# A change to a kernel

A Trainium2 kernel in raw Bass. Each change is traced through the code before it is run; then its result is given, and at the end why.

## The inputs

From the reference program:

~~~python
D_MODEL = 2048
BATCH = 1
SEQ = 512
DEPTH = 1
DEC_BATCH = 1
DEC_SEQ = 32
PAST_LEN = 512
CHUNK = 64
MIX_WIDTH = D_MODEL
A_DK = 64
A_DV = 2 * A_DK
A_HEADS = (MIX_WIDTH // 2) // A_DV
B_DH = 64
B_HEADS = (MIX_WIDTH // 2) // B_DH
B_KV_HEADS = B_HEADS // 4
B_GROUP = B_HEADS // B_KV_HEADS
WINDOW = 128
WINDOW_CHUNKS = WINDOW // CHUNK
D_FF = ((11 * D_MODEL // 4) + 127) // 128 * 128
CONV_W = 3
Q_BLOCK = 128
EPS = 1e-6
NEG = -1e30
A_QW = A_HEADS * 2 * A_DK
A_KW = A_HEADS * 2 * A_DK
A_VW = A_HEADS * A_DV
B_QW = B_HEADS * B_DH
B_KW = B_KV_HEADS * B_DH
B_VW = B_KV_HEADS * B_DH
IN_WIDTH = A_QW + A_KW + A_VW + B_QW + B_KW + B_VW
IN_SPLITS = [A_QW, A_QW + A_KW, A_QW + A_KW + A_VW, A_QW + A_KW + A_VW + B_QW,
             A_QW + A_KW + A_VW + B_QW + B_KW]
kernel_name = 'hybrid_diffattn_sinkswa_convffn_stream'
~~~

The reference program's inputs, by name, type and shape:

~~~text
x_prompt: float32 [1, 512, 2048]
x_sample: float32 [1, 32, 2048]
cache_a_k: float32 [1, 1, 512, 8, 128]
cache_a_v: float32 [1, 1, 512, 8, 128]
cache_b_k: float32 [1, 1, 128, 4, 64]
cache_b_v: float32 [1, 1, 128, 4, 64]
state_conv: float32 [1, 1, 2, 11264]
c_prompt: float32 [1, 2048]
c_sample: float32 [1, 2048]
w_mod: float32 [1, 2048, 12288]
b_mod: float32 [1, 12288]
g_attn: float32 [1, 2048]
w_in: float32 [1, 2048, 4608]
lambda_q1: float32 [1, 64]
lambda_k1: float32 [1, 64]
lambda_q2: float32 [1, 64]
lambda_k2: float32 [1, 64]
subln_g: float32 [1, 128]
sinks: float32 [1, 16]
w_out: float32 [1, 2048, 2048]
g_ffn: float32 [1, 2048]
w_up: float32 [1, 2048, 11264]
conv_w: float32 [1, 3, 11264]
conv_b: float32 [1, 11264]
w_down: float32 [1, 5632, 2048]
g_final: float32 [2048]
~~~

## The kernel

This version passes the check below. Parts that the changes do not touch are left out, as marked.

~~~python
from contextlib import ExitStack
import concourse.bass as bass
from concourse import mybir
F32 = mybir.dt.float32
F32R = mybir.dt.float32r
ALU = mybir.AluOpType
ACT = mybir.ActivationFunctionType
P = 128
D = 2048
KT = D // P
TP, TS = 512, 32
T = TP + TS
QT = TP // P
H0 = T // 2
HALF = [(0, H0), (H0, T - H0)]
PIECES = [[(0, H0, 0)], [(H0, TP - H0, 0), (TP, TS, 1)]]
BLK = 8
CW = BLK * P
NR = 4
NW = 4
PAST = 512
CHUNK = 64
A_HEADS, A_DK, A_DV = 8, 64, 128
B_HEADS, B_DH, B_GROUP = 16, 64, 4
SCALE = A_DK ** -0.5
A_QW = A_HEADS * 2 * A_DK
DFF = 5632
FT = DFF // P
GRP = 4
NG = FT // GRP
EPS = 1e-6
LAMBDA_INIT = 0.2
NEG_LARGE = -2.0 ** 110
LOWEST = -3.0e38
ZSLABS = 36
ZH = 2 * ZSLABS
OH = 2 * KT
MOD_EARLY = 32
MOD_TILES = 96
SH_A, SC_A, GT_A, SH_F, SC_F, GT_F = range(0, MOD_TILES, KT)
LG = 512
LGT = LG // P
LK = CW // LG
LPG = KT // LK
EG = 512
EGT = EG // P
E_GROUPS = MOD_EARLY // EGT
EK = CW // EG
EPG = KT // EK
EC = E_GROUPS * EPG
TAB = 640
def slope_a(h):
    return 2.0 ** (-8.0 * (h + 1) / A_HEADS)
def slope_b(h):
    return 2.0 ** (-8.0 * (h + 1) / B_HEADS)
SLABS = [(x, h) for h in range(A_HEADS) for x in "qkv"]
# ... lines 57 to 59 left out
SLAB_OF = {x: s for s, x in enumerate(SLABS)}
def kv_of(qi):
    return qi if qi < A_HEADS else A_HEADS + (qi - A_HEADS) // 4
TURNS = [(h, i) for h in range(A_HEADS) for i in range(6)]
TURNS += [(A_HEADS + u, i) for u in range(8) for i in range(4)]
def is_a(t):
    return TURNS[t][0] < A_HEADS
def has_out(t):
    return not (is_a(t) and TURNS[t][1] == 4)
# ... lines 69 to 89 left out
SLOTS = make_slots()
TAIL = len(SLOTS) - 6
TAIL_SPLITS = [range(0, 4), range(4, 8), range(8, 11), range(11, 14), range(14, 15), range(15, 16)]
# ... lines 93 to 129 left out
OUTS = [t for t in range(len(TURNS)) if has_out(t)]
OUT_COUNT = {t: n + 1 for n, t in enumerate(OUTS)}
OUT_A = {t: n + 1 for n, t in enumerate([t for t in OUTS if is_a(t)])}
OUT_B = {t: n + 1 for n, t in enumerate([t for t in OUTS if not is_a(t)])}
def scored_ahead(t):
    return is_a(t) or TURNS[t][1] > 0
def next_ahead(k):
    t = SLOTS[k + 1][3] if k + 1 < len(SLOTS) else None
    return t if t is not None and scored_ahead(t) else None
def prev_out(k, back):
    t = SLOTS[k - back][3] if k >= back else None
    return t if t is not None and has_out(t) else None
X_AT = 8
SUM_AT = X_AT + KT + 4
W_AT = 62
# ... lines 145 to 147 left out
LSUM = 2
LATE_AT = [2 + n * 48 // LATE1 for n in range(LATE1)] + [ZH + 1 + n * 28 // LATE2 for n in range(LATE2)]
SUM_OF = {LATE_AT[LPG * g + LPG - 1] + 2 + t: (g, LSUM * t)
          for g in range((LATE1 + LATE2) // LPG) for t in range(LGT // LSUM)}
assert len(SUM_OF) == (LATE1 + LATE2) // LPG * LGT // LSUM and max(SUM_OF) < ZH + OH
SCALE_AT = max(h for h, (g, t) in SUM_OF.items() if MOD_EARLY + LGT * g + t < SC_F + KT)
def late_of(hf, part, parts):
    if hf is None:
        return [], []
    c = [n for n, h in enumerate(LATE_AT) if h == hf]
    if parts == 1:
        return c[:1], c[1:]
    return (c[:1] if part == 0 else c[1:] if part == 1 else []), []
def early_tile(g):
    return (SC_A if g % 2 else SH_A) + EGT * (g // 2)
STREAM = [("e", _e) for _e in range(W_AT)] + [("w", 0), ("w", 1)] + [("e", _e) for _e in range(W_AT, EC)]
# ... lines 164 to 170 left out
HEAD = 4 * GRP
HEAD_LATE = {}
for _j in range(GRP):
    for _q in range(2):
        HEAD_LATE[_j, _q] = [LATE1 + LATE2 + 4 * _j + 2 * _q + _i for _i in range(2)]
STREAM += [("w", FC0 + _n) for _n in range(4)]
for _j in range(GRP):
    for _q in range(2):
        if _j:
            STREAM.append(("w", FC0 + 4 * _j + 2 + _q))
        STREAM += [("mod", _n) for _n in HEAD_LATE[_j, _q]]
    if _j + 1 < GRP:
        STREAM += [("w", FC0 + 4 * _j + 4), ("w", FC0 + 4 * _j + 5)]
RAW_OF = {x: r for r, x in enumerate(STREAM)}
def chunk_dmas(c):
    if c < ZH:
        x, qi = SLABS[c // 2]
        return 2 if x == "q" and qi >= A_HEADS else 1
    return 4 if c < FC0 and c % 2 else 1
LOADED = {}
_count = [0] * NR
for _r, _x in enumerate(STREAM):
    _count[_r % NR] += 16 * (chunk_dmas(_x[1]) if _x[0] == "w" else 1)
    LOADED[_x] = _count[_r % NR]
FFN_RAW = list(_count)
SC0 = FC0
assert len(STREAM) % NR == FC0 % NR == EC % NR == HEAD % NR == 0
LOOP_CHUNKS = 2 * GRP * 6
LAST_DOWN = 4 * GRP + LOOP_CHUNKS * (NG - 1) // 2
ROW_COUNTS = [2 * KT, MOD_TILES, 3 * KT] + [2 * FT] * 6
def build(nc, A, O):
    w_in, w_out, w_mod = A["w_in"][0], A["w_out"][0], A["w_mod"][0]
    w_up, w_down = A["w_up"][0], A["w_down"][0]
    scratch = nc.dram_tensor("x_transposed", (KT, P, T), F32, kind="Internal").ap()
    ctx = ExitStack()
    with ctx:
        def on(stack, name, shape, dt=F32):
            return stack.enter_context(nc.sbuf_tensor(name, shape, dt))
        def sem(name):
            return ctx.enter_context(nc.semaphore(name))
# ... lines 211 to 222 left out
        CT, BT, GT, CONV_W, CONV_B, STATE = 0, 1, 2, 3, 6, 7
        early = ExitStack()
        x_nat = [on(early, f"x_nat{i}", [P, D]) for i in range(QT + 1)]
        early.close()
        y_nat = on(early, "y_nat", [P, QT + 1, D])
        early.close()
        x_hi = on(ctx, "x_hi", [P, KT, T + 2], F32R)
        x_lo = on(ctx, "x_lo", [P, KT, T + 2], F32R)
        shift = slice(T, T + 2)
        st0 = ExitStack()
        xT = on(st0, "xT", [P, KT, T])
        n0_sq = [on(st0, f"n0_sq{i}", [P, T]) for i in range(2)]
        n0_acc, n0_rstd = on(st0, "n0_acc", [P, T]), on(st0, "n0_rstd", [P, T])
        lam = [on(st0, f"lambda{i}", [P, A_DK]) for i in range(4)]
        mod_rows = [on(st0, f"mod_rows{i}", [2, EG]) for i in range(2)]
        rows = on(st0, "rows", [P, 9, P])
        st0.close()
        st1 = ExitStack()
        zq = [on(st1, f"zq{i}", [P, T]) for i in range(2)]
        zk = [on(st1, f"zk{i}", [P, T]) for i in range(2)]
        zv = on(st1, "zv", [P, T])
        v_nat = [on(st1, f"v_nat{i}", [P, 5 * P]) for i in range(2)]
        k_nat = on(st1, "k_nat", [P, 5 * P])
        past_k = on(st1, "past_k", [P, 4 * P])
        past_v = on(st1, "past_v", [P, 4 * P])
# ... lines 248 to 280 left out
        def late_at(n, first, size):
            return (late_z if n < LATE1 else late_f)[:, first:first + size]
        def acc_d(g):
            return late_at(LPG * g, LG * (g % 2), LG)
        def acc_p(g):
            return late_at(LPG * g, LG * (2 + g % 2), LG)
        def late_prod(n, k):
            return late_at(n, 2048 + CW * (n % 2) + LG * k, LG)
        u_last = on(st3, "u_last", [P, 2 * FT, 4])
        u_rows = on(st3, "u_rows", [P, 4, P])
        st3.close()
        f_sq, f_sum = cv, ext[1][:, 0:T]
        ps = ctx.enter_context(nc.psum_tensor("ps", [P, 8, 512], F32))
        psw = ps[:, :, :].rearrange("p b n -> p (b n)")
        def bank(b, n=1):
            return psw[:, 512 * b:512 * (b + n)]
        G = [bank(0), bank(1)]
        S = [bank(2, 2), bank(4, 2)]
        def out_bank(hf):
            return bank(hf % (2 if hf < ZH else 4))
        B6, B7 = bank(6), bank(7)
        ld_x, ld_rows, ld_small, scratch_out = sem("ld_x"), sem("ld_rows"), sem("ld_small"), sem("scratch_out")
        ld_c, e_ev, e_t, e_tev = sem("ld_c"), sem("e_ev"), sem("e_t"), sem("e_tev")
        sq_mul, sq_add = sem("sq_mul"), sem("sq_add")
        ld_raw = [sem(f"ld_raw{i}") for i in range(NR)]
        consts, rows_t, rows_ev, cs_ok = sem("consts"), sem("rows_t"), sem("rows_ev"), sem("cs_ok")
        xt_t, xt_ev = sem("xt_t"), sem("xt_ev")
        sq_ok, ss_ok, sd_ok, rs_ok = sem("sq_ok"), sem("ss_ok"), sem("sd_ok"), sem("rs_ok")
        m_used, m_late, mod_ok = sem("m_used"), sem("m_late"), sem("mod_ok")
        late_d, late_act, late_p, n_aff2 = sem("late_d"), sem("late_act"), sem("late_p"), sem("n_aff2")
        n_mul, n_aff, n_hi, x_ok = sem("n_mul"), sem("n_aff"), sem("n_hi"), sem("x_ok")
# ... lines 312 to 333 left out
        def w_in_cols(s):
            x, i = SLABS[s]
            if i < A_HEADS:
                return [("qkv".index(x) * A_QW + P * i, P)]
            m, base = (i - A_HEADS) // 4 if x == "q" else i - A_HEADS, 3 * A_QW
            if x == "q":
                head = 2 * B_GROUP * m + (i - A_HEADS) % 4
                return [(base + B_DH * head, B_DH), (base + B_DH * (head + B_GROUP), B_DH)]
            return [(base + B_HEADS * B_DH + (256 if x == "v" else 0) + P * m, P)]
        @block.sync
        def _(sp):
            def slot_free(old):
                if old[0] == "w":
                    sp.wait_ge(s_lo, old[1] + 1)
                elif old[0] == "e":
                    sp.wait_ge(m_used, old[1] + 1)
                else:
                    sp.wait_ge(late_d, LK * (old[1] + 1))
                    sp.wait_ge(late_act, old[1] + 1)
            for r, x in enumerate(STREAM):
                slot = r % NR
                q = (r - X_AT - NR - 5) // 4
                if r % 4 == 1 and 0 <= q < 4:
                    sp.wait_ge(xt_ev, 4 * q + 4)
                    sp.dma_start(scratch[4 * q:4 * q + 4].rearrange("k p t -> p k t"), xT[:, 4 * q:4 * q + 4, :]
                                 ).then_inc(scratch_out, 16)
                if r >= NR:
                    slot_free(STREAM[r - NR])
                dst = w_raw[slot][:, :].rearrange("p (k n) -> p k n", n=P)
                if x[0] == "e":
                    c0, r0 = P * early_tile(x[1] // EPG), EK * P * (x[1] % EPG)
                    sp.dma_start(w_raw[slot][:, :].rearrange("p (k n) -> p k n", n=EG),
                                 w_mod[r0:r0 + EK * P, c0:c0 + EG].rearrange("(k p) n -> p k n", p=P)
                                 ).then_inc(ld_raw[slot], 16)
                elif x[0] == "mod":
                    c0, r0 = P * MOD_EARLY + LG * (x[1] // LPG), LK * P * (x[1] % LPG)
                    sp.dma_start(w_raw[slot][:, :].rearrange("p (k n) -> p k n", n=LG),
                                 w_mod[r0:r0 + LK * P, c0:c0 + LG].rearrange("(k p) n -> p k n", p=P)
                                 ).then_inc(ld_raw[slot], 16)
                elif x[1] < ZH:
                    s, half = x[1] // 2, x[1] % 2
                    at = 0
                    for c0, n in w_in_cols(s):
                        src = w_in[1024 * half:1024 * half + 1024, c0:c0 + n]
                        sp.dma_start(dst[:, :, at:at + n], src.rearrange("(k p) n -> p k n", p=P)
                                     ).then_inc(ld_raw[slot], 16)
                        at += n
# ... lines 381 to 398 left out
            def up(c, nth, j, k, base):
                slot = c % NR
                sp.wait_ge(s_lo, nth - NR + 1)
                sp.dma_start(w_raw[slot][:, :].rearrange("p (k n) -> p k n", n=P),
                             w_up[1024 * k:1024 * k + 1024, bass.ds(base + P * j, P)]
                             .rearrange("(k p) n -> p k n", p=P)).then_inc(ld_raw[slot], 16)
            def down(c, nth, g, n0_):
                slot = c % NR
                sp.wait_ge(s_lo, nth - NR + 1)
                sp.dma_start(w_raw[slot][:, :].rearrange("p (k n) -> p k n", n=256),
                             w_down[bass.ds(g * (GRP * P), GRP * P), P * n0_:P * n0_ + 256]
                             .rearrange("(k p) n -> p k n", p=P)).then_inc(ld_raw[slot], 16)
# ... lines 411 to 420 left out
            for t, ready, n in ((0, f_scd, 1), (2, f_sca, 1), (1, f_scd, 2), (3, f_sca, 2)):
                sp.wait_ge(ready, n)
                sp.dma_start(O["y_p"][0, P * t:P * t + P, :], y_nat[:, t, :]).then_inc(store, 16)
            sp.wait_ge(f_scd, 3)
            sp.dma_start(O["y_s"][0], y_nat[0:TS, QT, :]).then_inc(store, 16)
            sp.wait_ge(store, 16 * (QT + 1))
        @block.gpsimd
        def _(pool):
            own = [0]
            def step(ins):
                own[0] += 1
                ins.then_inc(pool_own, 1)
                pool.wait_ge(pool_own, own[0])
# ... lines 434 to 439 left out
            tiled = lambda a: a.rearrange("(k p) -> k p", p=P)
            pool.dma_start(rows[0:MOD_TILES, BT, :], tiled(A["b_mod"][0])).then_inc(ld_rows, 16)
            pool.dma_start(rows[0:KT, GT, :], tiled(A["g_attn"][0])).then_inc(ld_rows, 16)
            pool.dma_start(rows[KT:2 * KT, GT, :], tiled(A["g_ffn"][0])).then_inc(ld_rows, 16)
            pool.dma_start(rows[2 * KT:3 * KT, GT, :], tiled(A["g_final"])).then_inc(ld_rows, 16)
            for i in range(3):
                pool.dma_start(rows[0:2 * FT, CONV_W + i, :], tiled(A["conv_w"][0, i])).then_inc(ld_rows, 16)
            pool.dma_start(rows[0:2 * FT, CONV_B, :], tiled(A["conv_b"][0])).then_inc(ld_rows, 16)
            for i in range(2):
                pool.dma_start(rows[0:2 * FT, STATE + i, :], tiled(A["state_conv"][0, 0, i])).then_inc(ld_rows, 16)
            bc = lambda a: a.partition_broadcast(P).rearrange("p a n -> p (a n)")
            pool.dma_start(sinks[:, :], bc(A["sinks"])).then_inc(ld_small, 16)
            for i, x in enumerate(("q1", "k1", "q2", "k2")):
                pool.dma_start(lam[i][:, :], bc(A[f"lambda_{x}"])).then_inc(ld_small, 16)
            def natural(ki, item):
                sem_, buf = (st_v, v_nat[ki % 2]) if item == "v" else (st_k, k_nat)
# ... lines 456 to 474 left out
            def load_past(which, ki):
                buf, sm = (past_k, ld_pk) if which == "k" else (past_v, ld_pv)
                if ki < A_HEADS:
                    src = A[f"cache_a_{which}"][0, 0, :, ki, :].rearrange("(t p) d -> p t d", p=P)
                    pool.dma_start(buf[:, :].rearrange("p (t d) -> p t d", d=P), src).then_inc(sm, 16)
                else:
                    m = ki - A_HEADS
                    src = A[f"cache_b_{which}"][0, 0, :, 2 * m:2 * m + 2, :].rearrange("t h d -> t (h d)")
                    pool.dma_start(buf[:, 0:P], src).then_inc(sm, 16)
            for x in "kv":
                pool.dma_start(O[f"b{x}_s"][0, 0, 0:P - TS], A[f"cache_b_{x}"][0, 0, TS:P]).then_inc(st_win, 16)
            pool.wait_ge(x_ok, KT)
            pool.wait_ge(scratch_out, 16 * 4)
            load_past("k", 0)
            load_past("v", 0)
            pool.dma_start(gsub[:, :], A["subln_g"].rearrange("a p -> p a")).then_inc(ld_sub, 16)
            step(pool.iota(tab_a[:, :], pattern=[[1, TAB]], base=-512, channel_multiplier=-1,
                           allow_small_or_imprecise_dtypes=True))
            step(pool.tensor_scalar(tab[0][:, :], tab_a[:, :], -1.0, None, ALU.mult))
            step(pool.tensor_scalar(tab[1][:, :], tab_a[:, :], 0.0, -2.0, ALU.max, ALU.mult))
            step(pool.tensor_tensor(tab_a[:, :], tab_a[:, :], tab[1][:, :], ALU.add))
            step(pool.memset(tab_a[0:CHUNK, 512 + CHUNK:TAB], NEG_LARGE))
# ... lines 497 to 511 left out
            def rstd(t):
                pool.wait_ge(t_o, OUT_A[t])
                n = pv_blocks(t)[0][0]
                s = stats[0:n, t % 4, :]
                step(pool.tensor_scalar(s[:, 18:19], s[:, 17:18], 1.0 / A_DV, EPS, ALU.mult, ALU.add))
                pool.tensor_tensor(s[:, 19:20], s[:, 18:19], minus_half[0:n, :], ALU.pow).then_inc(t_rstd, 1)
            def late_add(n):
                g, p = n // LPG, n % LPG
                if p == 0 and g >= 2:
                    pool.wait_ge(m_late, LGT * (g - 1))
                if n == LATE1:
                    pool.wait_ge(x_ok, 2 * KT)
                pool.wait_ge(late_act, n + 1)
                acc = acc_p(g)
                if n:
                    pool.wait_ge(late_p, n)
                for k in range(1 if p == 0 else 0, LK):
                    ins = pool.tensor_tensor(acc, late_prod(n, 0) if p == 0 and k == 1 else acc, late_prod(n, k),
                                             ALU.add)
                    if k < LK - 1:
                        step(ins)
                ins.then_inc(late_p, 1)
            table(0)
            next_table, next_pk, next_pv = 1, 1, 1
            for k, (hf, part, parts, t, item) in enumerate(SLOTS):
# ... lines 537 to 550 left out
                if pt is not None and TURNS[pt][1] == (5 if is_a(pt) else 3):
                    last_of_kv = pt + 1 == len(TURNS) or kv_of(TURNS[pt + 1][0]) != kv_of(TURNS[pt][0])
                    if last_of_kv and next_pv < 10:
                        pool.wait_ge(t_pv, OUT_COUNT[pt])
                        load_past("v", next_pv)
                        next_pv += 1
                for n in end:
                    late_add(n)
            def x_back(q):
                pool.dma_start(x1[:, 4 * q:4 * q + 4, :], scratch[4 * q:4 * q + 4].rearrange("k p t -> p k t")
                               ).then_inc(xr[q], 16)
            pool.wait_ge(t_score, len(TURNS))
            x_back(0)
            pool.wait_ge(t_pv, len(OUTS))
            pool.wait_ge(st_k, 16 * 20)
            pool.wait_ge(st_v, 16 * 20)
            x_back(1)
            pool.wait_ge(t_otev, len(OUTS))
            x_back(2)
            x_back(3)
            for n in range(LATE1, LATE1 + LATE2):
                late_add(n)
# ... lines 573 to 588 left out
        def _(act):
            own = [0]
            def step(ins):
                own[0] += 1
                ins.then_inc(act_own, 1)
                act.wait_ge(act_own, own[0])
            tiled = lambda a: a.rearrange("(k p) -> k p", p=P)
            act.dma_start(rows[0:KT, 0, :], tiled(A["c_prompt"][0])).then_inc(ld_c, 16)
            act.dma_start(rows[KT:2 * KT, 0, :], tiled(A["c_sample"][0])).then_inc(ld_c, 16)
            for t in range(QT):
                act.dma_start(x_nat[t][:, :], A["x_prompt"][0, P * t:P * t + P, :]).then_inc(ld_x, 16)
            act.dma_start(x_nat[QT][0:TS, :], A["x_sample"][0]).then_inc(ld_x, 16)
            act.wait_ge(rows_ev, 1)
            act.activation(cs[:, :, :].rearrange("p k g -> p g k"),
                           cols[:, CT, 0:2 * KT].rearrange("p (g k) -> p g k", g=2), ACT.Silu).then_inc(cs_ok, 1)
            act.wait_ge(consts, 4)
            def root(n, dst):
                act.wait_ge(ss_ok, n + 1)
                act.activation(dst, bank(4 if n else 0, 2)[:, 0:T], ACT.Sqrt, bias=eps, scale=1.0 / D).then_inc(sd_ok, 1)
            def hi(c, raw, count):
                act.wait_ge(ld_raw[raw], count)
                act.activation(w_hi[c % NW][:, :], w_raw[raw][:, :], ACT.Copy).then_inc(s_hi, 1)
            def hi_early(c):
                if c >= NW:
                    act.wait_ge(g_done, 2 * ((c - NW) // 2) + 2)
                hi(c, RAW_OF[("w", c)] % NR, LOADED[("w", c)])
            def h_hi(kt):
                act.wait_ge(n_mul, kt + 1)
                for a, c, g in ((0, TP, 0), (TP, TS, 1)):
                    ins = act.activation(x_hi[:, kt, a:a + c], xT[:, kt, a:a + c], ACT.Identity,
                                         bias=mod[:, SH_A + kt, g:g + 1])
                ins.then_inc(n_hi, 1)
            def group_out(g):
                act.wait_ge(m_used, EPG * (g + 1))
                if g >= 2:
                    act.wait_ge(e_t, g - 1)
                act.activation(mod_rows[g % 2][:, :], bank(7 - g % 2)[0:2, :], ACT.Copy).then_inc(e_ev, 1)
            for kt in range(KT):
                if (X_AT + kt) % EPG == 0:
                    group_out((X_AT + kt) // EPG - 1)
                act.wait_ge(xt_t, kt + 1)
                b = bank(2 * (kt % 2), 2)[:, 0:T]
                if kt >= 2:
                    act.wait_ge(sq_add, max(1, kt - 2))
                act.activation(n0_sq[kt % 2][:, :], b, ACT.Square).then_inc(sq_mul, 1)
                act.activation(xT[:, kt, :], b, ACT.Copy).then_inc(xt_ev, 1)
                if kt == 0:
                    act.wait_ge(lam_dot, 2)
# ... lines 637 to 648 left out
            group_out(6)
            hi_early(0)
            hi_early(1)
            group_out(7)
            for kt in range(3 * EGT, KT):
                h_hi(kt)
            def late_mul(n):
                x = ("mod", n)
                act.wait_ge(ld_raw[RAW_OF[x] % NR], LOADED[x])
                if n >= 2:
                    act.wait_ge(late_p, n - 1)
                if n == LATE1:
                    act.wait_ge(x_ok, 2 * KT)
                for k in range(LK):
                    kt = LK * (n % LPG) + k
                    ins = act.activation(late_prod(n, k), w_raw[RAW_OF[x] % NR][:, LG * k:LG * k + LG],
                                         ACT.Copy, scale=cs[:, kt, 1:2])
                ins.then_inc(late_act, 1)
            def softmax_exp(t):
                act.wait_ge(t_ttr, t + 1)
                st = stats[:, t % 4, :]
                for np_, _pc, sc, n, _tc, _e, _q, _k, i in segments(t):
                    n += 0 if is_a(t) else 1
                    sb = scores[t % 2][0:np_, sc:sc + n]
                    ins = act.activation(sb, sb, ACT.Exp, bias=st[0:np_, 4 + i:5 + i],
                                         accum_out=st[0:np_, 8 + i:9 + i])
                ins.then_inc(t_exp, 1)
            for k, (hf, part, parts, t, item) in enumerate(SLOTS):
                pt, pp = prev_out(k, 1), prev_out(k, 2)
                if pp is not None and is_a(pp):
                    act.wait_ge(t_rstd, OUT_A[pp])
                    n = pv_blocks(pp)[0][0]
                    act.activation(o_norm[0:n, 0:P], o_raw[0:n, :], ACT.Copy, scale=stats[0:n, pp % 4, 19:20]
                                   ).then_inc(t_on_a, 1)
                if t is not None and scored_ahead(t):
# ... lines 684 to 687 left out
                        n = P * len(pv_blocks(pt)[0][3])
                        act.activation(probsT[:, 0:n], B6[:, 0:n], ACT.Copy).then_inc(b6_free, 1)
                    else:
                        act.activation(probsT[:, 0:P], B6[:, 0:P], ACT.Copy)
                        act.activation(probsT[0:TS, P:P + TS], B6[0:TS, P:P + TS], ACT.Copy).then_inc(b6_free, 1)
                if hf is not None and part == 0 and hf + 2 < FC0:
                    hi_early(hf + 2)
                if pp is not None:
                    act.wait_ge(t_ot, OUT_COUNT[pp])
                    if TURNS[pp][0] >= KT - 8:
                        act.wait_ge(m_late, LATE1 // LPG * LGT)
                    if is_a(pp):
                        act.wait_ge(small_ok, 1)
                    for n, c, tok, _b in pv_blocks(pp):
                        ins = act.activation(oT[:, TURNS[pp][0], tok:tok + n], B7[:, 256 + c:256 + c + n], ACT.Copy,
                                             scale=gsub[:, 0:1] if is_a(pp) else 1.0)
                    ins.then_inc(t_otev, 1)
                if t is not None and not scored_ahead(t):
                    softmax_exp(t)
# ... lines 707 to 709 left out
                if hf is None:
                    for kt in TAIL_SPLITS[k - TAIL]:
                        act.wait_ge(g_done, ZH)
                        act.wait_ge(t_otev, len(OUTS) if kt == KT - 1 else OUT_COUNT[4 * (kt - 8) + 51] if kt >= 8
                                    else OUT_COUNT[6 * kt + 5])
                        act.activation(x_hi[:, kt, 0:T], oT[:, kt, :], ACT.Copy).then_inc(n_hi, 1)
                if pt is not None:
                    act.wait_ge(t_pv, OUT_COUNT[pt])
                    act.wait_ge(t_comb, OUT_COUNT[pt])
                    st = stats[:, pt % 4, :]
                    if is_a(pt):
# ... lines 721 to 752 left out
            act.wait_ge(g_free, ZH)
            act.activation(x_hi[:, :, shift], mod[:, SH_F:SH_F + KT, :], ACT.Copy).then_inc(sh_hi, 1)
            for hf in range(ZH, ZH + OH):
                if hf + 2 < FC0:
# ... lines 757 to 760 left out
            def hi_ffn(f):
                n, i = f
                if n < HEAD and i is None:
                    hi(n, RAW_OF[("w", FC0 + n)] % NR, LOADED[("w", FC0 + n)])
                    return
                count = FFN_RAW[n % NR] + 16 * ((n - HEAD) // NR + 1)
                hi(n, n % NR, count if i is None else i * (LOOP_CHUNKS // NR * 16) + count)
# ... lines 768 to 770 left out
            def x1_hi(kt, h):
                act.wait_ge(g_free, ZH + 2 * kt + h + 1)
                for a, n, g in PIECES[h]:
                    ins = act.activation(x_hi[:, kt, a:a + n], x1[:, kt, a:a + n], ACT.Copy,
                                         scale=mod[:, SC_F + kt, g:g + 1])
                ins.then_inc(n_hi, 1)
# ... lines 777 to 786 left out
            def add_shift(x, J):
                act.wait_ge(u_ev, J * 4 + (2 * x + 2))
                for a, n, g in ((0, TP, 0), (TP, TS, 1)):
                    u = ext[x][:, a + 2 + 2 * g:a + 2 + 2 * g + n]
                    ins = act.activation(u, u, ACT.Identity, bias=u_shift[x][:, g:g + 1])
                ins.then_inc(u_sh, 1)
# ... lines 793 to 828 left out
            def squares(kts):
                for kt in kts:
                    act.wait_ge(d_ev, 4 + 8 * GRP * (NG - 1) + 2 * kt + 2)
                    if kt >= 2:
                        act.wait_ge(f_add, kt - 1)
                    act.activation(f_sq[kt % 2][:, 0:T], x1[:, kt, :], ACT.Square).then_inc(f_square, 1)
            def y_out(kts):
                for kt in kts:
                    act.wait_ge(f_t, kt + 1)
                    b = 2 * (kt % 2)
                    act.activation(y_nat[:, 0:QT, P * kt:P * kt + P],
                                   bank(b)[:, :].rearrange("p (t n) -> p t n", n=P), ACT.Copy)
                    act.activation(y_nat[0:TS, QT, P * kt:P * kt + P], bank(b + 1)[0:TS, 0:P], ACT.Copy
                                   ).then_inc(f_ev, 1)
# ... lines 843 to 867 left out
        def _(dve):
            own = [0]
            def step(ins):
                own[0] += 1
                ins.then_inc(dve_own, 1)
                dve.wait_ge(dve_own, own[0])
            def row_out(i):
                n = ROW_COUNTS[i]
                dve.wait_ge(rows_t, i + 1)
                dve.tensor_copy(cols[:, i, 0:n], psw[:, 2048 + P * i:2048 + P * i + n]).then_inc(rows_ev, 1)
            row_out(0)
            def add_square(kt, x, sq, acc):
                if kt == 0:
                    step(dve.tensor_tensor(acc, x[:, 0, :], x[:, 0, :], ALU.mult))
                    return
                step(dve.tensor_tensor(sq, x[:, kt, :], x[:, kt, :], ALU.mult))
                ins = dve.tensor_tensor(acc, acc, sq, ALU.add)
                if kt == KT - 1:
                    ins.then_inc(sq_ok, 1)
                else:
                    step(ins)
            def scales(row, g_row, count):
                for g in range(2):
                    ins = dve.scalar_tensor_tensor(out=mod[:, row:row + count, g], in0=mod[:, row:row + count, g],
                                                   scalar=1.0, in1=cols[:, GT, g_row:g_row + count],
                                                   op0=ALU.add, op1=ALU.mult)
                ins.then_inc(mod_ok, 1)
            def inverse(n, x):
                dve.wait_ge(sd_ok, n + 1)
                step(dve.reciprocal(x, x))
            def x1_lo(kt, h):
                dve.wait_ge(n_hi, 2 * KT + KT * h + kt + 1)
                for a, n, g in PIECES[h]:
                    ins = dve.scalar_tensor_tensor(out=x_lo[:, kt, a:a + n], in0=x1[:, kt, a:a + n],
                                                   scalar=mod[:, SC_F + kt, g:g + 1],
                                                   in1=x_hi[:, kt, a:a + n].bitcast(F32),
                                                   op0=ALU.mult, op1=ALU.subtract)
                ins.then_inc(x_ok, 1)
            def lo(c, raw, nth):
                dve.wait_ge(s_hi, nth + 1)
                dve.tensor_tensor(w_lo[c % NW][:, :], w_raw[raw][:, :], w_hi[c % NW][:, :].bitcast(F32), ALU.subtract
                                  ).then_inc(s_lo, 1)
            def group_mod(g):
                t0 = early_tile(g)
                dve.wait_ge(e_t, g + 1)
                for st in range(2):
                    ins = dve.tensor_tensor(mod[:, t0:t0 + EGT, st], bank(5)[:, st:2 * EGT:2],
                                            cols[:, BT, t0:t0 + EGT], ALU.add)
                ins.then_inc(e_tev, 1)
                if g % 2:
                    dve.wait_ge(e_tev, g + 1)
                    scales(t0, t0 - SC_A, EGT)
            def h_mul(kt):
                for a, c, g in ((0, TP, 0), (TP, TS, 1)):
                    ins = dve.scalar_tensor_tensor(out=xT[:, kt, a:a + c], in0=xT[:, kt, a:a + c],
                                                   scalar=mod[:, SC_A + kt, g:g + 1], in1=n0_rstd[:, a:a + c],
                                                   op0=ALU.mult, op1=ALU.mult)
                ins.then_inc(n_mul, 1)
            def h_lo(kt):
                dve.wait_ge(n_hi, kt + 1)
                for a, c, g in ((0, TP, 0), (TP, TS, 1)):
                    ins = dve.scalar_tensor_tensor(out=x_lo[:, kt, a:a + c], in0=xT[:, kt, a:a + c],
                                                   scalar=mod[:, SH_A + kt, g:g + 1],
                                                   in1=x_hi[:, kt, a:a + c].bitcast(F32), op0=ALU.add, op1=ALU.subtract)
                ins.then_inc(x_ok, 1)
            dve.wait_ge(rows_t, len(ROW_COUNTS))
            for i in range(1, len(ROW_COUNTS)):
                row_out(i)
            dve.wait_ge(ld_small, 80)
            for i in range(2):
                a, b = lam[2 * i], lam[2 * i + 1]
# ... lines 939 to 942 left out
            for kt in range(1, KT):
                dve.wait_ge(sq_mul, kt + 1)
                if kt > 1:
                    dve.wait_ge(sq_add, kt - 1)
                ins = dve.tensor_tensor(n0_acc[:, :], n0_sq[0][:, :] if kt == 1 else n0_acc[:, :],
                                        n0_sq[kt % 2][:, :], ALU.add)
                ins.then_inc(sq_ok if kt == KT - 1 else sq_add, 1)
            dve.wait_ge(lam_exp, 1)
            step(dve.tensor_tensor(tiny[:, 3:4], tiny[:, 5:6], tiny[:, 4:5], ALU.subtract))
            step(dve.tensor_scalar(neg_lam, tiny[:, 3:4], -LAMBDA_INIT, None, ALU.add))
            group_mod(1)
            group_mod(2)
            dve.wait_ge(sd_ok, 1)
            dve.reciprocal(n0_rstd[:, :], n0_rstd[:, :]).then_inc(rs_ok, 1)
            dve.wait_ge(rs_ok, 1)
            dve.wait_ge(scratch_out, 16 * 4)
            for q in range(4):
                for g in range(max(3, 2 * q), 2 * q + 2):
                    if g == E_GROUPS - 1:
                        lo(0, RAW_OF[("w", 0)] % NR, 0)
                        lo(1, RAW_OF[("w", 1)] % NR, 1)
                    group_mod(g)
                dve.wait_ge(mod_ok, q + 1)
                for kt in range(EGT * q, EGT * q + EGT):
                    h_mul(kt)
# ... lines 968 to 971 left out
            def lo_early(c):
                lo(c, RAW_OF[("w", c)] % NR, c)
            def late_cols(tile, n, b):
                for st in range(2):
                    ins = dve.tensor_tensor(mod[:, tile:tile + n, st], b[:, H0 + st:H0 + 2 * n:2],
                                            cols[:, BT, tile:tile + n], ALU.add)
                return ins
            def late_out(hf):
                if hf not in SUM_OF:
                    return None
                g, t = SUM_OF[hf]
                return late_cols(MOD_EARLY + LGT * g + t, LSUM, out_bank(hf))
            def late_sum(n):
                x = ("mod", n)
                g = n // LPG
                dve.wait_ge(ld_raw[RAW_OF[x] % NR], LOADED[x])
                if n % LPG == 0 and g >= 2:
                    dve.wait_ge(m_late, LGT * (g - 1))
                if n == LATE1:
                    dve.wait_ge(x_ok, 2 * KT)
                for k in range(LK):
                    kt = LK * (n % LPG) + k
                    w, c = w_raw[RAW_OF[x] % NR][:, LG * k:LG * k + LG], cs[:, kt, 0:1]
                    if kt == 0:
                        ins = dve.tensor_scalar(acc_d(g), w, c, None, ALU.mult)
                    else:
# ... lines 998 to 1001 left out
            def z_out(hf):
                dve.wait_ge(g_done, hf + 1)
                x, i = SLABS[hf // 2]
                buf = zq[i % 2] if x == "q" else zk[i % 2] if x == "k" else zv
                a, n = HALF[hf % 2]
                ins = dve.tensor_scalar(buf[:, a:a + n], G[hf % 2][:, 0:n], SCALE if x == "q" else 1.0, None, ALU.mult)
                (late_out(hf) or ins).then_inc(g_free, 1)
            def softmax_max(t):
                qi, i = TURNS[t]
                dve.wait_ge(t_score, t + 1)
                if any(x < t for x in OUTS):
                    dve.wait_ge(t_comb, max(OUT_COUNT[x] for x in OUTS if x < t))
                dve.wait_ge(tab_ok, qi + 1)
                st, sb, segs = stats[:, t % 4, :], scores[t % 2], segments(t)
# ... lines 1016 to 1088 left out
            def gated(n, h, b, gate):
                for a, m, g in PIECES[h]:
                    ins = dve.scalar_tensor_tensor(out=x1[:, n, a:a + m], in0=b[:, a - HALF[h][0]:a - HALF[h][0] + m],
                                                   scalar=mod[:, gate + n, g:g + 1], in1=x1[:, n, a:a + m],
                                                   op0=ALU.mult, op1=ALU.add)
                return ins
            def lo_ffn(f):
                n, i = f
                if n < HEAD and i is None:
                    lo(n, RAW_OF[("w", FC0 + n)] % NR, SC0 + n)
                    return
                lo(n, n % NR, SC0 + n if i is None else i * LOOP_CHUNKS + (SC0 + n))
# ... lines 1101 to 1136 left out
            def evict(x, J):
                first = isinstance(J, int) and J == 0
                for h in range(2):
                    dve.wait_ge(u_done, J * 4 + (x + 2 * h + 1 if first else 2 * x + h + 1))
                    b = bank(2 * x + h)
                    if h:
                        dve.tensor_copy(u_shift[x][:, :], b[:, H0:H0 + 2])
                    for a, n, g in PIECES[h]:
                        c = a - HALF[h][0]
                        ins = dve.tensor_tensor(ext[x][:, a + 2 + 2 * g:a + 2 + 2 * g + n], b[:, c:c + n],
                                                n2_rstd[:, a:a + n], ALU.mult)
                    ins.then_inc(u_ev, 1)
# ... lines 1149 to 1165 left out
            def down_out(q, jj, Jd):
                dve.wait_ge(d_done, Jd * 8 + (q + 1))
                gated(4 * jj + q // 2, q % 2, bank(4 + q % 4), GT_F).then_inc(d_ev, 1)
# ... lines 1169 to 1238 left out
        def _(pe):
            def row(i):
                n = ROW_COUNTS[i]
                pe.transpose(psw[:, 2048 + P * i:2048 + P * i + n], rows[0:n, i, :], ident[0:n, 0:n]).then_inc(rows_t, 1)
            pe.wait_ge(consts, 4)
            pe.wait_ge(ld_c, 32)
            row(0)
            def sum_squares(n, acc):
                pe.wait_ge(sq_ok, n + 1)
                b = 4 if n else 0
                pe.matmul(bank(b), ones[:, :], acc[:, 0:TP], start=True, stop=True)
                pe.matmul(bank(b + 1)[:, 0:TS], ones[:, :], acc[:, TP:T], start=True, stop=True).then_inc(ss_ok, 1)
            def group_columns(g):
                pe.wait_ge(e_ev, g + 1)
                if g:
                    pe.wait_ge(e_tev, g)
                for t in range(EGT):
                    mm = pe.transpose(bank(5)[:, 2 * t:2 * t + 2], mod_rows[g % 2][0:2, P * t:P * t + P],
                                      ident[0:2, 0:2])
                mm.then_inc(e_t, 1)
            for e in range(EC):
# ... lines 1260 to 1273 left out
                if e == 5:
                    pe.wait_ge(ld_rows, 16 * 10)
                    for i in range(1, len(ROW_COUNTS)):
                        row(i)
# ... lines 1278 to 1280 left out
                if 0 <= kt < KT:
                    if kt == 0:
                        pe.wait_ge(ld_x, 16 * (QT + 1))
                    if kt >= 2:
                        pe.wait_ge(xt_ev, kt - 1)
                    b = bank(2 * (kt % 2), 2)
                    for t in range(QT):
                        pe.transpose(b[:, P * t:P * t + P], x_nat[t][:, P * kt:P * kt + P], ident[:, :])
                    pe.transpose(b[:, TP:T], x_nat[QT][0:TS, P * kt:P * kt + P], ident[0:TS, 0:TS]).then_inc(xt_t, 1)
                if e == SUM_AT:
                    pe.wait_ge(xt_ev, KT)
                    sum_squares(0, n0_acc)
            group_columns(E_GROUPS - 1)
            def products(out, n, hi_w, lo_w, hi_x, lo_x, first, last):
                pe.matmul(out[:, 0:n], hi_w, hi_x, start=first, stop=False)
                pe.matmul(out[:, 0:n], hi_w, lo_x, start=False, stop=False)
                return pe.matmul(out[:, 0:n], lo_w, hi_x, start=False, stop=last)
            def late_tile(g, t, n, b):
                pe.wait_ge(late_d, KT * (g + 1))
                pe.wait_ge(late_p, LPG * (g + 1))
                for i in range(n):
                    for st, acc in enumerate((acc_d(g), acc_p(g))):
                        c = H0 + 2 * i + st
                        mm = pe.matmul(b[:, c:c + 1], acc[:, P * (t + i):P * (t + i) + P], ones[:, 0:1],
                                       start=True, stop=True)
                mm.then_inc(m_late, n)
# ... lines 1307 to 1327 left out
            def z_ready(ki_or_qi, what):
                pe.wait_ge(g_free, 2 * SLAB_OF[(what, ki_or_qi)] + 2)
# ... lines 1330 to 1346 left out
            def bank6(use):
                if use > 1:
                    pe.wait_ge(b6_free, use - 1)
            def turn_probs(t):
                if is_a(t):
                    pe.wait_ge(t_comb, OUT_COUNT[t])
                else:
                    pe.wait_ge(t_exp, t + 1)
                bank6(USE6[("p", t)])
                for np_, _c, _tok, blocks in pv_blocks(t):
                    for sc, n, _src, _tile, _vc, _vn, _oc, tc in blocks:
                        mm = pe.transpose(B6[0:n, tc:tc + np_], scores[t % 2][0:np_, sc:sc + n], ident[0:np_, 0:np_])
                mm.then_inc(b6_done, 1)
# ... lines 1360 to 1374 left out
            def turn_output(t):
                if is_a(t):
                    pe.wait_ge(t_on_a, OUT_A[t])
                else:
                    pe.wait_ge(t_on_b, OUT_B[t])
                for np_, c, _tok, _b in pv_blocks(t):
                    mm = pe.transpose(B7[:, 256 + c:256 + c + np_], o_norm[0:np_, c:c + P], ident[0:np_, 0:np_])
                mm.then_inc(t_ot, 1)
# ... lines 1383 to 1403 left out
                def products_between(c):
                    if hf is not None:
                        tiles(hf, range(cut[c], cut[c + 1]))
                    elif k > TAIL and c:
                        tiles(ZH + c - 1, TAIL_SPLITS[k - TAIL - 1])
# ... lines 1409 to 1427 left out
            def lo_ready(f):
                n, i = f
                pe.wait_ge(s_lo, SC0 + n + 1 if i is None else i * LOOP_CHUNKS + (SC0 + n + 1))
# ... lines 1431 to 1450 left out
            def down(Jd, f, par, halves=range(8)):
                for q in halves:
                    c, nn, h = f[0] + q // 4, q % 4 // 2, q % 2
                    if q % 4 == 0:
                        lo_ready((c, f[1]))
                    pe.wait_ge(d_ev, Jd * 8 + (q + 1))
                    a, n = HALF[h]
                    for kt in range(GRP):
                        w = slice(256 * kt + P * nn, 256 * kt + P * nn + P)
                        mm = products(bank(4 + q % 4), n, w_hi[c % NW][:, w], w_lo[c % NW][:, w], y_hi[par][:, kt, a:a + n],
                                      y_lo[par][:, kt, a:a + n], kt == 0, kt == GRP - 1)
                    mm.then_inc(d_done, 1)
# ... lines 1463 to 1473 left out
            with pe.Fori(0, (NG - 1) // 2) as i:
                for gg in range(2):
                    for jj in range(GRP):
                        J = i * (2 * GRP) + (GRP * (gg + 1) + jj)
# ... lines 1478 to 1484 left out
            def y_turn(kts):
                for kt in kts:
                    pe.wait_ge(f_mul, kt + 1)
                    if kt >= 2:
                        pe.wait_ge(f_ev, kt - 1)
                    b = bank(2 * (kt % 2), 2)
                    for t in range(QT):
                        pe.transpose(b[:, P * t:P * t + P], xg[kt % 2][:, P * t:P * t + P], ident[:, :])
                    pe.transpose(b[0:TS, 512:512 + P], xg[kt % 2][:, TP:T], ident[:, :]).then_inc(f_t, 1)
# ... lines 1494 to 1510 left out
_INS = ["x_prompt", "x_sample", "cache_a_k", "cache_a_v", "cache_b_k", "cache_b_v", "state_conv", "c_prompt",
        "c_sample", "w_mod", "b_mod", "g_attn", "w_in", "lambda_q1", "lambda_k1", "lambda_q2", "lambda_k2",
        "subln_g", "sinks", "w_out", "g_ffn", "w_up", "conv_w", "conv_b", "w_down", "g_final"]
_OUTS = [("y_p", (1, TP, D)), ("y_s", (1, TS, D)), ("ak_p", (1, 1, TP, A_HEADS, 2 * A_DK)),
# ... lines 1515 to 1518 left out
def kernel(**inputs):
# ... lines 1520 to 1524 left out
    for name in _INS:
        a = np.ascontiguousarray(inputs[name])
        arrays[f"in_{name}"] = a
        A[name] = nc.dram_tensor(f"in_{name}", a.shape, mybir.dt.from_np(a.dtype), kind="ExternalInput").ap()
    for name, shape in _OUTS:
        O[name] = nc.dram_tensor(f"out_{name}", shape, F32, kind="ExternalOutput").ap()
# ... lines 1531 to 1534 left out
~~~

## The check

Each version is built for the chip and then run in the instruction-level simulator with its race detector on. The run must end, and the outputs must be finite and agree with the reference within bounds. A version can fail by a data race, a semaphore race, a deadlock, NaN or inf, wrong values, a read of memory that it has not written, or a refusal by the build. The simulator fills memory that was never written with NaN and refuses most reads of bytes that still belong to an earlier tile. The race detector takes semaphore waits and drains, with what follows from them, as order. Queue order serves between TensorE's matmuls and transposes, except in the row-tile case below; on another engine it does not order a compute instruction's write after an earlier compute instruction's read, whatever the distance. It also counts as data races, when nothing orders them, two engines on one PSUM bank and 32-partition quadrant, reads included; two matmuls from different row tiles of one tiling mode into one bank and quadrant; and two Pool instructions in which different Q7 cores both read or both write the same 16 partitions, the cores being counted from each operand's start partition. A wait on an engine's compute instruction covers its earlier compute instructions. Most reads of SBUF or PSUM bytes last written under another tensor's name are refused, padding included.

## Change 1, to the kernel above

~~~diff
--- before.py
+++ after.py
@@ -181,6 +181,7 @@
         STREAM += [("mod", _n) for _n in HEAD_LATE[_j, _q]]
     if _j + 1 < GRP:
         STREAM += [("w", FC0 + 4 * _j + 4), ("w", FC0 + 4 * _j + 5)]
+X_OUT = {EC + 4: 2, EC + 6: 3, EC + 8: 0, EC + 10: 1}
 RAW_OF = {x: r for r, x in enumerate(STREAM)}
 def chunk_dmas(c):
     if c < ZH:
@@ -230,12 +231,16 @@
         x_lo = on(ctx, "x_lo", [P, KT, T + 2], F32R)
         shift = slice(T, T + 2)
         st0 = ExitStack()
+        rows_st = ExitStack()
+        rows = on(rows_st, "rows", [P, 9, P])
+        rows_st.close()
+        hT = on(st0, "hT", [P, KT, T])
+        n0_acc = on(st0, "n0_acc", [P, T])
         xT = on(st0, "xT", [P, KT, T])
         n0_sq = [on(st0, f"n0_sq{i}", [P, T]) for i in range(2)]
-        n0_acc, n0_rstd = on(st0, "n0_acc", [P, T]), on(st0, "n0_rstd", [P, T])
+        n0_rstd = on(st0, "n0_rstd", [P, T])
         lam = [on(st0, f"lambda{i}", [P, A_DK]) for i in range(4)]
         mod_rows = [on(st0, f"mod_rows{i}", [2, EG]) for i in range(2)]
-        rows = on(st0, "rows", [P, 9, P])
         st0.close()
         st1 = ExitStack()
         zq = [on(st1, f"zq{i}", [P, T]) for i in range(2)]
@@ -352,9 +357,9 @@
                     sp.wait_ge(late_act, old[1] + 1)
             for r, x in enumerate(STREAM):
                 slot = r % NR
-                q = (r - X_AT - NR - 5) // 4
-                if r % 4 == 1 and 0 <= q < 4:
-                    sp.wait_ge(xt_ev, 4 * q + 4)
+                if r in X_OUT:
+                    q = X_OUT[r]
+                    sp.wait_ge(xt_ev, KT)
                     sp.dma_start(scratch[4 * q:4 * q + 4].rearrange("k p t -> p k t"), xT[:, 4 * q:4 * q + 4, :]
                                  ).then_inc(scratch_out, 16)
                 if r >= NR:
@@ -484,7 +489,6 @@
             for x in "kv":
                 pool.dma_start(O[f"b{x}_s"][0, 0, 0:P - TS], A[f"cache_b_{x}"][0, 0, TS:P]).then_inc(st_win, 16)
             pool.wait_ge(x_ok, KT)
-            pool.wait_ge(scratch_out, 16 * 4)
             load_past("k", 0)
             load_past("v", 0)
             pool.dma_start(gsub[:, :], A["subln_g"].rearrange("a p -> p a")).then_inc(ld_sub, 16)
@@ -521,6 +525,8 @@
                     pool.wait_ge(m_late, LGT * (g - 1))
                 if n == LATE1:
                     pool.wait_ge(x_ok, 2 * KT)
+                if n == 0:
+                    pool.wait_ge(scratch_out, 32)
                 pool.wait_ge(late_act, n + 1)
                 acc = acc_p(g)
                 if n:
@@ -560,6 +566,7 @@
                 pool.dma_start(x1[:, 4 * q:4 * q + 4, :], scratch[4 * q:4 * q + 4].rearrange("k p t -> p k t")
                                ).then_inc(xr[q], 16)
             pool.wait_ge(t_score, len(TURNS))
+            pool.wait_ge(scratch_out, 64)
             x_back(0)
             pool.wait_ge(t_pv, len(OUTS))
             pool.wait_ge(st_k, 16 * 20)
@@ -615,7 +622,7 @@
             def h_hi(kt):
                 act.wait_ge(n_mul, kt + 1)
                 for a, c, g in ((0, TP, 0), (TP, TS, 1)):
-                    ins = act.activation(x_hi[:, kt, a:a + c], xT[:, kt, a:a + c], ACT.Identity,
+                    ins = act.activation(x_hi[:, kt, a:a + c], hT[:, kt, a:a + c], ACT.Identity,
                                          bias=mod[:, SH_A + kt, g:g + 1])
                 ins.then_inc(n_hi, 1)
             def group_out(g):
@@ -655,6 +662,8 @@
             def late_mul(n):
                 x = ("mod", n)
                 act.wait_ge(ld_raw[RAW_OF[x] % NR], LOADED[x])
+                if n == 0:
+                    act.wait_ge(scratch_out, 32)
                 if n >= 2:
                     act.wait_ge(late_p, n - 1)
                 if n == LATE1:
@@ -694,6 +703,8 @@
                     hi_early(hf + 2)
                 if pp is not None:
                     act.wait_ge(t_ot, OUT_COUNT[pp])
+                    if OUT_COUNT[pp] == 1:
+                        act.wait_ge(scratch_out, 64)
                     if TURNS[pp][0] >= KT - 8:
                         act.wait_ge(m_late, LATE1 // LPG * LGT)
                     if is_a(pp):
@@ -919,14 +930,14 @@
                     scales(t0, t0 - SC_A, EGT)
             def h_mul(kt):
                 for a, c, g in ((0, TP, 0), (TP, TS, 1)):
-                    ins = dve.scalar_tensor_tensor(out=xT[:, kt, a:a + c], in0=xT[:, kt, a:a + c],
+                    ins = dve.scalar_tensor_tensor(out=hT[:, kt, a:a + c], in0=xT[:, kt, a:a + c],
                                                    scalar=mod[:, SC_A + kt, g:g + 1], in1=n0_rstd[:, a:a + c],
                                                    op0=ALU.mult, op1=ALU.mult)
                 ins.then_inc(n_mul, 1)
             def h_lo(kt):
                 dve.wait_ge(n_hi, kt + 1)
                 for a, c, g in ((0, TP, 0), (TP, TS, 1)):
-                    ins = dve.scalar_tensor_tensor(out=x_lo[:, kt, a:a + c], in0=xT[:, kt, a:a + c],
+                    ins = dve.scalar_tensor_tensor(out=x_lo[:, kt, a:a + c], in0=hT[:, kt, a:a + c],
                                                    scalar=mod[:, SH_A + kt, g:g + 1],
                                                    in1=x_hi[:, kt, a:a + c].bitcast(F32), op0=ALU.add, op1=ALU.subtract)
                 ins.then_inc(x_ok, 1)
@@ -955,7 +966,6 @@
             dve.wait_ge(sd_ok, 1)
             dve.reciprocal(n0_rstd[:, :], n0_rstd[:, :]).then_inc(rs_ok, 1)
             dve.wait_ge(rs_ok, 1)
-            dve.wait_ge(scratch_out, 16 * 4)
             for q in range(4):
                 for g in range(max(3, 2 * q), 2 * q + 2):
                     if g == E_GROUPS - 1:
@@ -985,6 +995,8 @@
                 x = ("mod", n)
                 g = n // LPG
                 dve.wait_ge(ld_raw[RAW_OF[x] % NR], LOADED[x])
+                if n == 0:
+                    dve.wait_ge(scratch_out, 32)
                 if n % LPG == 0 and g >= 2:
                     dve.wait_ge(m_late, LGT * (g - 1))
                 if n == LATE1:
~~~

### Trace

**1. The hunks.**
- `X_OUT` maps stream index to chunk: EC+4→2, EC+6→3, EC+8→0, EC+10→1.
- `rows` gets its own stack, closed before `hT` opens. `hT` [P,16,544], `n0_acc`, then `xT` and the rest follow in `st0`.
- SP: the four scratch stores move to the `X_OUT` indices, each behind `xt_ev` ≥ 16.
- Pool: the wait for `scratch_out` 64 before the first loads goes; 32 is waited in `late_add(0)`, and 64 before `x_back(0)`.
- ACT: `h_hi` reads `hT`. `late_mul(0)` waits 32, and the first `oT` write waits 64.
- DVE: `h_mul` writes `hT` from `xT`, and `h_lo` reads `hT`. The wait for 64 before the h loop goes; `late_sum(0)` waits 32.

**2. Layout.** Per partition, relative to the start of `st0`: `rows` takes 9·128·4 = 4608 bytes at 0, and `hT` takes 16·544·4 = 34816 bytes also at 0. `n0_acc` is 34816..36992 and `xT` is 36992..71808. Chunk q of `xT` is 8704 bytes: chunk 0 at 36992, chunk 1 at 45696, chunk 2 at 54400, chunk 3 at 63104. Growth is one `hT` less the overlaid `rows`, about 30 KB. The full total needs lines that are left out, so no total is formed.

**3. `rows` under `hT`.** Can a DMA or a transpose still use `rows` when `h_mul(0)` writes? PE waits `ld_c` 32 for row 0 and `ld_rows` 16*10 for the others; the printed loads are 1+3+3+1+2 = 10. DVE runs `dve.wait_ge(rows_t, len(ROW_COUNTS))`, which is 9, well before `h_mul`. Every transpose is therefore finished, and every row load before it. `hT` is read only after `h_mul` wrote it: ACT waits `n_mul` kt+1 and then reads both pieces, 0:512 and 512:544, which `h_mul` wrote. No byte is read under the wrong name.

**4. `hT` hand-offs.** `h_lo(kt)` on DVE reads `hT` that DVE wrote. It waits `n_hi` kt+1, and ACT's `h_hi` waited `n_mul` kt+1, so the write is ordered before. First trip kt=0: `n_mul` 1, `n_hi` 1. Middle kt=8: 9 and 9. Last kt=15: 16 and 16. All operands are in SBUF and legal. The input `xT` was written by ACT; PE waits `xt_ev` KT before `sum_squares`, ACT waits `ss_ok`, DVE waits `sd_ok` 1, so it is complete. The scratch DMA and `h_mul` both only read `xT` now, so removing the DVE wait for 64 frees nothing dangerous there. `n0_acc` was merely moved.

**5. SP sources and issue.** All four stores wait `xt_ev` 16, so each chunk is complete. E_GROUPS = 8, EPG = 8, so EC = 64, and the four stores come at r = 68, 70, 72, 74. The first 66 stream entries are e0..e61, w0, w1, e62, e63. Entries from 66 on are in lines left out.

Could the new wait deadlock? Chunk 3 is issued at r=70 before that trip's `slot_free(STREAM[66])`. Reaching it needs the slots of entries up to 65 free, all "e" or early "w", whose release needs no `scratch_out`. So 32 is reachable. Reaching 64 needs entries up to 69 released; a "mod" there needs only the 32. No cycle appears.

**6. What 32 proves.** `late_mul(0)`, `late_add(0)` and `late_sum(0)` wait `scratch_out` ≥ 32, evidently meaning that chunks 2 and 3, the first two issued, have left `xT`. The late accumulators then reuse those bytes. Does 32 mean that?

All four stores do `.then_inc(scratch_out, 16)` on one semaphore. The Trainium skill's DMA page says that each participating engine posts its own +1 for its own share, that completion is not FIFO per issuing engine, and that two DMAs in flight sharing one semaphore let the later one's early completions fill the earlier one's count. With chunks 2, 3, 0 and 1 in flight, 32 can be made of, say, 16 from chunk 2, 10 from chunk 3 and 6 from chunk 0.

**7. Is chunk 0 held back until the wait has passed?** SP never waits on `scratch_out`. Between r=70 and r=72 its waits are `slot_free(STREAM[66])` and `slot_free(STREAM[67])`; at r=72 the store is issued before `slot_free(STREAM[68])`. So chunk 0 would be ordered after the consumers' wait only if mod 0 were entry 66 or 67, since its release needs `late_d` and `late_act` behind the 32.

`LATE_AT[0]` = 2, so mod 0 belongs to half 2, while `hi_early(hf + 2)` consumes w2 at half 0 and w3 at half 1. In consumption order w2 and w3 are entries 66 and 67, and mod 0 is 68 or later. The filling lines are left out, so this is read from the consumption order rather than from the text. On that order the release of 67 is `s_lo` 4, from `lo` of w3, ahead of `late_sum(0)` on DVE. It says nothing about `scratch_out`. Chunk 0 is then issued with chunks 2 and 3 possibly in flight, and also before any engine has met its 32. Chunk 1 at r=74 likewise need not be behind the wait.

**8. Consequence.** Different increments can meet the wait for 32: a semaphore race first. Behind it, the late writers may overwrite chunk 2 or 3 while its store still reads, a data race of the same root. Whether `late_z` lies over exactly those chunks sits in lines left out, but the faulty count does not depend on it.

**9. Remaining waits.** Waits for 64 count all four stores, so they are sound. The one before the first `oT` write (`OUT_COUNT[pp] == 1`) covers the later `oT` writes on ACT. `x_back(0)` reads scratch after 64, and x_back 1 to 3 follow on Pool. `load_past` writes `past_k` and `past_v` at about 18560..22656, computed from the printed `st1` sizes, inside `hT`; `x_ok` 16 puts every `h_lo` before, and `h_hi` through `n_hi`. That closes. Other `st1` tensors that might pass 36992 are left out.

**10. Weighing.** The `hT` split, the `rows` overlay and the full-count waits hold. The partial wait of 32 on a semaphore shared by four unsequenced stores does not, unless the left-out stream lines put mod 0 at entry 66 or 67. The `xr[q]` semaphores beside it are one per chunk, the form that this wait lacks. The forecast is a semaphore race on `scratch_out`, with a data race on `xT` second.

Verdict before the run: it fails with a semaphore race (chance of passing: 22 in 100).

### Result

The version failed with a semaphore race.

~~~text
SemaphoreRace: DVE (I-5051) waits for semaphore $103 scratch_out >= 32, which can be met by SP (I-191) (incremented it to 32) and also by SP (I-197) (incremented it to 48): on hardware the wait may pass after either.
~~~

## Trying a fix

Steps 6 and 7 found this fault. DVE I-5051 is the wait for 32 in `late_sum(0)`. SP I-191 fits the second store, chunk 3; I-197 fits chunk 0, raising `scratch_out` to 48. Chunks 2 and 3 need their own count; the ACT and Pool waits share the slip.

~~~diff
--- before.py
+++ after.py
@@ -306,4 +306,5 @@
         B6, B7 = bank(6), bank(7)
         ld_x, ld_rows, ld_small, scratch_out = sem("ld_x"), sem("ld_rows"), sem("ld_small"), sem("scratch_out")
+        scratch_high = sem("scratch_high")
         ld_c, e_ev, e_t, e_tev = sem("ld_c"), sem("e_ev"), sem("e_t"), sem("e_tev")
         sq_mul, sq_add = sem("sq_mul"), sem("sq_add")
@@ -362,5 +363,5 @@
                     sp.wait_ge(xt_ev, KT)
                     sp.dma_start(scratch[4 * q:4 * q + 4].rearrange("k p t -> p k t"), xT[:, 4 * q:4 * q + 4, :]
-                                 ).then_inc(scratch_out, 16)
+                                 ).then_inc(scratch_high if q >= 2 else scratch_out, 16)
                 if r >= NR:
                     slot_free(STREAM[r - NR])
@@ -527,5 +528,5 @@
                     pool.wait_ge(x_ok, 2 * KT)
                 if n == 0:
-                    pool.wait_ge(scratch_out, 32)
+                    pool.wait_ge(scratch_high, 32)
                 pool.wait_ge(late_act, n + 1)
                 acc = acc_p(g)
@@ -567,5 +568,6 @@
                                ).then_inc(xr[q], 16)
             pool.wait_ge(t_score, len(TURNS))
-            pool.wait_ge(scratch_out, 64)
+            pool.wait_ge(scratch_high, 32)
+            pool.wait_ge(scratch_out, 32)
             x_back(0)
             pool.wait_ge(t_pv, len(OUTS))
@@ -664,5 +666,5 @@
                 act.wait_ge(ld_raw[RAW_OF[x] % NR], LOADED[x])
                 if n == 0:
-                    act.wait_ge(scratch_out, 32)
+                    act.wait_ge(scratch_high, 32)
                 if n >= 2:
                     act.wait_ge(late_p, n - 1)
@@ -705,5 +707,6 @@
                     act.wait_ge(t_ot, OUT_COUNT[pp])
                     if OUT_COUNT[pp] == 1:
-                        act.wait_ge(scratch_out, 64)
+                        act.wait_ge(scratch_high, 32)
+                        act.wait_ge(scratch_out, 32)
                     if TURNS[pp][0] >= KT - 8:
                         act.wait_ge(m_late, LATE1 // LPG * LGT)
@@ -997,5 +1000,5 @@
                 dve.wait_ge(ld_raw[RAW_OF[x] % NR], LOADED[x])
                 if n == 0:
-                    dve.wait_ge(scratch_out, 32)
+                    dve.wait_ge(scratch_high, 32)
                 if n % LPG == 0 and g >= 2:
                     dve.wait_ge(m_late, LGT * (g - 1))
~~~

Each semaphore now gets two increments of 16 and is waited for only at its full 32, so no later store can fill a count. The old waits for 64 become one wait on each semaphore, with the same four stores behind them. One more semaphore is used. The remaining risks are a data race where tensors in left-out lines cover another part of `xT`, or a left-out wait on `scratch_out`. Both look unlikely. Chance of passing: 84 in 100.

The patched version passed the check.

The pass confirms that a full count per pair, `scratch_high` for chunks 2 and 3 and `scratch_out` for 0 and 1, cures the reported race; it was not run on a chip. Every store keeps its place, and the waits for all four stores keep their meaning. Pool's wait on `scratch_high` before `x_back(0)` only repeats the one in `late_add(0)`. The two left-out risks of the forecast did not show. No hunk was run alone.

## Why change 1 failed

The deciding rule is in the message and on the Trainium skill's DMA page: with two DMAs in flight on one semaphore, the later one's early completions can fill the earlier one's count. Before the change the printed waits were for `16 * 4`, the full count, which no other increment could fill.

A chip could pass the wait early too. The late writers could then overwrite `xT` still being stored, if their buffers lie over it; that layout is left out, and corruption on a chip is not run.

The trace in hindsight. Step 6 decided it, and step 7 supplied the order at r = 72.

Step 7 rested on left-out stream lines when it placed mod 0 at entry 68 or later; the reported race agrees that chunk 0 was not held behind the wait. Its "Chunk 1 at r=74 likewise need not be behind the wait" stays open for DVE and ACT: if mod 0 is entry 68, `slot_free` at r = 72 holds chunk 1 behind the waits for 32 on DVE and ACT, but not behind Pool's, since it reads `late_d` and `late_act` and not `late_p`. Its "also before any engine has met its 32" says too much: no printed wait orders the issue of chunk 0 against those waits, so it may come before or after them, and that missing order is enough for the race.

The second fault of the forecast, a data race on `xT`, was not reported; step 8 left the overlap with `late_z` open. The patched version removes its root, since 32 on `scratch_high` is a full count.

To carry over. When a wait for the full count of several DMAs on one semaphore is cut to a partial count, check that every later DMA on that semaphore is issued only after the wait has passed, or only after the DMAs that it counts have completed; otherwise give each group waited for its own semaphore.
